# A change to a kernel

A Trainium2 kernel in Tile. Each change is traced through the code before it is run; then its result is given, and at the end why.

## The inputs

From the reference program:

~~~python
D_MODEL = 1024
BATCH = 1
SEQ = 256
DEPTH = 2
SGU_CHUNK = 128
SGU_GROUPS = 4
SGU_WIDTH = 512
SGU_GROUP_W = SGU_WIDTH // SGU_GROUPS
SSM_WIDTH = 512
SSM_GROUP = 16
SSM_GROUPS = SSM_WIDTH // SSM_GROUP
SSM_STATE = 64
DT_MIN = 0.001
DT_MAX = 0.1
ATT_HEADS = 8
HEAD_DIM = 64
ATT_WIDTH = ATT_HEADS * HEAD_DIM
MOBA_BLOCK = 256
MOBA_TOPK = 3
Q_CHUNK = 128
N_BRANCH = 3
IN_COLS = 2 * SGU_WIDTH + SSM_WIDTH + 3 * ATT_WIDTH + N_BRANCH * D_MODEL
D_FF = -(-8 * D_MODEL // (3 * 256)) * 256
DN_ALPHA = (2 * DEPTH) ** 0.25
DN_BETA = (8 * DEPTH) ** -0.25
LN_EPS = 1e-5
NEG_INF = -1e30
kernel_name = "gated_hybrid_gmlp_s5_moba_deepnorm"
~~~

The reference program's inputs, by name, type and shape:

~~~text
x: float32 [1, 256, 1024]
w_in: float32 [2, 1024, 6144]
sgu_ln_g: float32 [2, 512]
sgu_ln_b: float32 [2, 512]
sgu_w: float32 [2, 4, 128, 128]
sgu_b: float32 [2, 4, 128]
ssm_lambda_re: float32 [2, 32, 64]
ssm_lambda_im: float32 [2, 32, 64]
ssm_log_dt: float32 [2, 32]
ssm_b_re: float32 [2, 32, 64, 16]
ssm_b_im: float32 [2, 32, 64, 16]
ssm_c_re: float32 [2, 32, 16, 64]
ssm_c_im: float32 [2, 32, 16, 64]
ssm_d: float32 [2, 512]
glu_w: float32 [2, 512, 512]
glu_b: float32 [2, 512]
w_branch_a: float32 [2, 512, 1024]
w_branch_b: float32 [2, 512, 1024]
w_branch_c: float32 [2, 512, 1024]
w_out: float32 [2, 1024, 1024]
ln1_g: float32 [2, 1024]
ln1_b: float32 [2, 1024]
ffn_w1: float32 [2, 1024, 2816]
ffn_w3: float32 [2, 1024, 2816]
ffn_w2: float32 [2, 2816, 1024]
ln2_g: float32 [2, 1024]
ln2_b: float32 [2, 1024]
~~~

## The kernel

This version passes the check below. Parts that the changes do not touch are left out, as marked.

~~~python
import math
from contextlib import ExitStack
import concourse.bass as bass
import concourse.tile as tile
from concourse import mybir
from concourse._compat import with_exitstack
from concourse.masks import make_identity
F32 = mybir.dt.float32
F32R = mybir.dt.float32r
I32 = mybir.dt.int32
AF = mybir.ActivationFunctionType
OP = mybir.AluOpType
AX = mybir.AxisListType
P = 128
D = 1024
S = 256
DEPTH = 2
KD = D // P
FFT = 22
ALPHA = (2 * DEPTH) ** 0.25
EPS = 1e-5
GC = 0.044715
GS = math.sqrt(2.0 / math.pi)
BIG = 2.56e32
LC, NCH = 8, 32
SSM_AT = (38.0, 17.0)
W2_STEP = (3, 2, 2, 2, 2, 2, 2, 1, 2)
RAW, NSP, LOOK = 3, 7, 4
TGB = 5
SHIFT = {"0am4": 0.75, "0an4": 0.75, "0as1": 1, "0as7": -0.25, "0at1": 0.25, "0at4": 0.75, "0at5": -1, "0av4": 0.75, "0bc7": 0.75, "0bt0": 0.75, "0cc0": -0.25, "0cc1": -0.25, "0cc2": -0.25, "0cc3": -0.25, "0tab0": 0.5, "0tab1": 0.5, "0tab2": 0.5, "0tab3": 0.5, "0tab4": 0.5, "0tab5": 0.5, "0tab6": 0.5, "0tab7": 2.0, "0ut0": -0.5, "0ut1": -0.5, "1an0": -0.75, "1an1": -0.75, "1an3": -0.75, "1an4": -0.75, "1an5": -0.75, "1an6": -0.75, "1an7": -0.75, "1at0": 0.25, "1at1": 0.25, "1at2": 0.25, "1at3": 0.25, "1at4": 0.25, "1at5": 0.25, "1at6": 0.25, "1at7": -0.25, "1av0": 0.25, "1av1": 0.25, "1av2": -0.25, "1av4": 0.25, "1av5": 0.25, "1av6": 0.25, "1av7": 0.25, "1scc": 0.75, "1sd0": 0.75, "1sd1": 0.75, "1si1": -0.5, "1sm0": 0.75, "1sm1": 0.75, "1ss0": 0.75, "1ss1": 0.75, "1ut0": -0.25, "1ut1": -0.25, "1yg": 0.75, "1yo": 1.25, "1yp0": 0.75, "1yp1": 0.75, "1zs": 0.75}
ATT_AT, ATT_STEP = 24.5, 3.75
ASB = 2
def piece_plan():
    plan = []
    plan += [("in_as", 2560, q) for q in range(4)]
    plan += [("in_as", 1024, q) for q in range(4)]
    plan += [("in_as", 512, q) for q in range(4)]
    plan += [("in_ws", P * m, 0) for m in range(4)]
    plan += [("in_ws", 2048 + P * m, 0) for m in range(4)]
    plan += [("in_ws", 1536 + P * m, 0) for m in range(4)]
    for b in (0, 2):
        if b == 2:
            plan += [("in_as", 3072 + D, q) for q in range(4)]
        for c in range(2):
            plan += [("in_as", 3072 + b * D + 512 * c, q) for q in range(4)]
            plan += [("br" + "abc"[b], 512 * c, q) for q in range(2)]
    plan += [("in_as", 3072 + D + 512, q) for q in range(2)]
    plan += [("glu", m, 0) for m in range(2)]
    plan += [("in_as", 3072 + D + 512, q) for q in range(2, 4)]
    plan += [("brb", 512 * c, q) for c in range(2) for q in range(2)]
    plan += [("out", 512 * c, q) for c in range(2) for q in range(4)]
    plan += [("w1as", 0, q) for q in range(4)] + [("w3as", 0, q) for q in range(4)]
    done = 0
    for i in range(9):
        m = 4 + 2 * i
        plan += [("w1", m, 0), ("w1", m + 1, 0), ("w3", m, 0), ("w3", m + 1, 0)]
        plan += [("w2", kk, 0) for kk in range(done, done + W2_STEP[i])]
        done += W2_STEP[i]
    plan += [("w2", kk, 0) for kk in range(done, FFT)]
    return plan
PLAN = piece_plan()
NPC = len(PLAN)
class Weights:
    def __init__(self, nc, pool, wts):
        self.nc, self.pool, self.wts = nc, pool, wts
        self.n = DEPTH * NPC
        self.raw, self.split = {}, {}
        self.nr = self.ns = self.at = self.fin = 0
    def load(self, upto):
        while self.nr < min(upto, self.n):
            t = self.pool.tile([P, 1024], F32, tag="raw", name=f"raw{self.nr}", bufs=RAW)
            for c in self.parts(self.nr):
                self.nc.sync.dma_start(t[:, c], self.wts[self.nr][:, c])
            self.raw[self.nr] = t
            self.nr += 1
    def parts(self, i):
        return [slice(0, 512), slice(512, 1024)] if i == 0 else [slice(0, 1024)]
    def advance(self):
        nc = self.nc
        while self.ns < min(self.at + LOOK, self.fin + NSP, self.n):
            i = self.ns
            self.load(i + 1)
            t = self.raw.pop(i)
            hi = self.pool.tile([P, 1024], F32R, tag="whi", name=f"whi{i}", bufs=NSP)
            lo = self.pool.tile([P, 1024], F32R, tag="wlo", name=f"wlo{i}", bufs=NSP)
            for p in self.parts(i):
                nc.scalar.activation(hi[:, p], t[:, p], AF.Copy)
                nc.vector.tensor_tensor(lo[:, p], t[:, p], hi[:, p].bitcast(F32), OP.subtract)
            self.split[i] = (hi, lo)
            self.ns += 1
            self.load(i + 1 + RAW)
    def get(self, what):
        assert PLAN[self.at % NPC][0] == what, (PLAN[self.at % NPC], what)
        self.at += 1
        self.advance()
        return self.split.pop(self.at - 1)
    def finish(self):
        self.fin += 1
        self.advance()
class Flow:
    def __init__(self):
        self.pos, self.n, self.events = 0.0, 0, []
    def at(self, t, f):
        self.events.append((t, self.n, f))
        self.n += 1
    def after(self, d, f):
        self.at(self.pos + d, f)
    def tick(self, d=0.5):
        self.pos += d
        while True:
            due = [e for e in self.events if e[0] <= self.pos + 1e-9]
            if not due:
                return
            e = min(due, key=lambda e: e[:2])
            self.events.remove(e)
            e[2]()
@with_exitstack
def tile_hybrid_trunk(ctx: ExitStack, tc: tile.TileContext, x, xt, wts, prm, sbc, sgw, sgb, lng, sgl, out):
    nc = tc.nc
    V, A, G, T_ = nc.vector, nc.scalar, nc.gpsimd, nc.tensor
    cp = ctx.enter_context(tc.tile_pool(name="cp", bufs=1))
    wp = ctx.enter_context(tc.tile_pool(name="wp", bufs=1))
    sp = ctx.enter_context(tc.tile_pool(name="sp", bufs=1))
    psum = ctx.enter_context(tc.tile_pool(name="psum", bufs=1, space=bass.MemoryType.PSUM))
    ctx.enter_context(tc.manual_schedule())
    def work(tag, shape=(P, 512), name=None, bufs=2):
        return sp.tile(list(shape), F32, tag=tag, name=name or tag, bufs=bufs)
    banks = list(range(8))
    def bank(name):
        n = banks.pop(0)
        return psum.tile([P, 512], F32, tag=f"b{n}", name=name), lambda: banks.append(n)
    W = Weights(nc, wp, wts)
    fl = Flow()
    tick, after = fl.tick, fl.after
    prs = sp.tile([P, 56 * DEPTH], F32, tag="as", name="prs", bufs=ASB)
    xT = cp.tile([P, 2, KD, S], F32R, name="xT")
    xres = [None, None]
    ident = cp.tile([P, P], F32, name="ident")
    dist = cp.tile([P, 384], F32, name="dist")
    mhalf = cp.tile([P, 1], F32, name="mhalf")
    xtmp = [sp.tile([P, 1024], F32, tag=n, name=f"xt{t}") for t, n in enumerate(("kT", "qT"))]
    def load_xt(t, h):
        nc.sync.dma_start(xtmp[t][:, 512 * h:512 * h + 512], xt[t][:, 512 * h:512 * h + 512])
    load_xt(0, 0)
    W.load(1)
    load_xt(1, 0)
    nc.sync.dma_start(prs, prm)
    W.load(2)
    load_xt(0, 1)
    load_xt(1, 1)
    W.load(RAW)
    def split_x(src, t, k0, n=4):
        hi = xT[:, 0, k0:k0 + n, t * P:(t + 1) * P]
        A.activation(hi, src, AF.Copy)
        V.tensor_tensor(xT[:, 1, k0:k0 + n, t * P:(t + 1) * P], src, hi.bitcast(F32), OP.subtract)
    def x_first(t, h):
        split_x(xtmp[t].rearrange("p (k s) -> p k s", k=8)[:, 4 * h:4 * h + 4, :], t, 4 * h)
# ... lines 158 to 160 left out
    for n in range(17):
        T_.matmul(wb[:, 0:S], wz[:, 0:P].bitcast(F32R), wz.bitcast(F32R), start=True, stop=True, skip_group_check=True)
    wdone()
    make_identity(nc, ident)
    G.iota(dist[:, 0:128], pattern=[[-1, 128]], base=0, channel_multiplier=1, allow_small_or_imprecise_dtypes=True)
    G.iota(dist[:, 128:384], pattern=[[-1, 256]], base=128, channel_multiplier=1, allow_small_or_imprecise_dtypes=True)
    G.affine_select(dist[:, 0:128], dist[:, 0:128], pattern=[[-1, 128]], compare_op=OP.is_ge, fill=BIG,
                    base=0, channel_multiplier=1)
# ... lines 169 to 171 left out
    qsc = cp.tile([P, 4], F32, name="qsc")
    for h in range(8):
        G.memset(qsc[64 * (h % 2):64 * (h % 2) + 64, h // 2:h // 2 + 1], -0.125 * 2.0 ** (h + 1))
    NS = DEPTH * 16
    par = {n: cp.tile([P, NS], F32, name="par_" + n) for n in ("r", "c", "s", "cr", "ci", "r8", "c8", "s8")}
    d_half = cp.tile([P, 4 * DEPTH], F32, name="d_half")
    gb_half = cp.tile([P, 4 * DEPTH], F32, name="gb_half")
    ops = []
    def ssm_params():
# ... lines 181 to 183 left out
        E = [V]
        def ts(o, i, s1, op0, s2=None, op1=None):
            e = E[0]
            if s2 is None:
                ops.append(lambda: e.tensor_scalar(o, i, s1, None, op0))
            else:
                ops.append(lambda: e.tensor_scalar(o, i, s1, s2, op0, op1))
        def tt(*a):
            e = E[0]
            ops.append(lambda: e.tensor_tensor(*a))
        def stt(*a):
            e = E[0]
            ops.append(lambda: e.scalar_tensor_tensor(*a))
        ta, tb, td, te, dt, th, em, sn, cn, ua, ub = (free.pop() for _ in range(11))
        ti = free.pop().bitcast(I32)
        magic = 12582912.0
        def horner(o, z, cs):
            ts(o, z, cs[0], OP.mult)
            for c in cs[1:]:
                stt(o, o, c, z, OP.add, OP.mult)
        def exp_parts(z):
            ts(ta, z, 89.0, OP.min, -104.0, OP.max)
            ts(tb, ta, 1.0 / math.log(2.0), OP.mult, magic, OP.add)
            ts(tb, tb, magic, OP.subtract)
            stt(ta, tb, -0.693359375, ta, OP.mult, OP.add)
            stt(ta, tb, 2.12194440e-4, ta, OP.mult, OP.add)
            horner(em, ta, [1.0 / math.factorial(k) for k in range(8, 0, -1)])
            ts(tb, tb, 128.0, OP.min, -127.0, OP.max)
            ts(ti, tb, 127.0, OP.add, 8388608.0, OP.mult)
            return ti.bitcast(F32)
        two = exp_parts(ldt)
        stt(dt, em, 1.0, two, OP.add, OP.mult)
# ... lines 216 to 220 left out
        tt(em, em, two, OP.mult)
        stt(em, two, 1.0, em, OP.subtract, OP.add)
        n1 = len(ops)
        ts(ua, th, 0.5, OP.mult)
        ts(ub, ua, 1.0 / math.pi, OP.mult, magic, OP.add)
        ts(ub, ub, magic, OP.subtract)
        for c in (3.140625, 9.67502593994140625e-4, 1.509957990978376432e-7):
            stt(ua, ub, -c, ua, OP.mult, OP.add)
# ... lines 229 to 254 left out
        tt(tb, em, lim, OP.mult)
        tt(ta, ta, tb, OP.subtract)
        tt(par["ci"], ta, te, OP.mult)
        tt(ta, par["r"], par["r"], OP.mult)
# ... lines 259 to 261 left out
        for co, so in ((tb, td), (te, em), (par["c8"], par["s8"])):
# ... lines 263 to 265 left out
            c, s = co, so
        ops.append(lambda: A.activation(d_half, prs[:, 3 * NS:3 * NS + 8], AF.Copy, scale=0.5))
        ops.append(lambda: A.activation(gb_half, prs[:, 3 * NS + 8:3 * NS + 16], AF.Copy, scale=0.5))
    ssm_params()
    def run_ops(n):
        for f in ops[:n]:
            f()
        del ops[:n]
    def mm(o, l, r, start, stop):
        T_.matmul(o, l, r, start=start, stop=stop, skip_group_check=True)
    def mm3(o, wh, wl, ah, al, start, stop, w_moves):
        prods = ((wh, ah), (wh, al), (wl, ah))
        for n, (w, a) in enumerate(prods):
            l, r = (a, w) if w_moves else (w, a)
            mm(o, l, r, start and n == 0, stop and n == 2)
    def act_mm(what, lhs, ktiles, evac, name, ev=1.0):
        npc = ktiles // 2
        outs, pcs = [None, None], []
        def go(q, t):
# ... lines 285 to 290 left out
            for kk in range(2):
                k = 2 * q + kk
                mm3(o, h[:, 512 * kk:512 * kk + 512], l[:, 512 * kk:512 * kk + 512],
                    lhs(0, k, t), lhs(1, k, t), k == 0, k == ktiles - 1, True)
            if q == npc - 1:
                after((ev[t] if isinstance(ev, (tuple, list)) else ev) + SHIFT.get(f"{fl.layer}e{name}", 0),
                      lambda: evac(t, *outs[t]))
            if t == 1:
                W.finish()
            tick()
        return go
    def act_stationary(what, lhs, ktiles, evac, name="pa", ev=1.0, mid=None):
        go = act_mm(what, lhs, ktiles, evac, name, ev)
        for q in range(ktiles // 2):
            if mid and q == ktiles // 4:
                mid()
            for t in range(2):
                go(q, t)
    def tile_by_tile(go, hooks={}):
        for t in range(2):
            for q in range(4):
                hooks.get((q, t), lambda: None)()
                go(q, t)
    def x_lhs(part, k, t):
        return xT[:, part, k, t * P:(t + 1) * P]
    def w_stationary(what, o):
        h, l = W.get(what)
        for k in range(KD):
            mm3(o, h[:, P * k:P * k + P], l[:, P * k:P * k + P], xT[:, 0, k, :], xT[:, 1, k, :],
                k == 0, k == KD - 1, False)
            if k == 3:
                tick()
        W.finish()
        tick()
    def ws_pair(what, name):
        b, done = bank(name)
        b = b.rearrange("p (m s) -> p m s", m=2)
        for m in range(2):
            w_stationary(what, b[:, m, :])
        return b, done
    def gelu2(o, src, half=False, then=None, done=None, d=0.5):
        shp = list(src.shape)
        q = work("gq", name="gq", bufs=3)[:, :math.prod(shp[1:])]
        if len(shp) == 3:
            q = q.rearrange("p (a b) -> p a b", a=shp[1])
        A.activation(q, src, AF.Square, scale=math.sqrt(GC * (4 if half else 1)))
        def f1():
            V.scalar_tensor_tensor(q, q, 1.0, src, OP.add, OP.mult)
            A.activation(q, q, AF.Tanh, scale=GS * (2 if half else 1))
            after(d, f2)
        def f2():
            V.scalar_tensor_tensor(o, q, 1.0, src, OP.add, OP.mult)
            if done:
                done()
            if then:
                after(d, then)
        after(d, f1)
    def rstd_of(st, eps):
        mv = sp.tile([P, 2], F32, tag="mv", name="mv", bufs=2)
        V.bn_aggr(mv, st)
        ve = sp.tile([P, 1], F32, tag="ve", name="ve", bufs=2)
        G.tensor_scalar(ve, mv[:, 1:2], eps, None, OP.add)
        rs = sp.tile([P, 1], F32, tag="rs", name="rs", bufs=2)
        G.tensor_tensor(rs, ve, mhalf, OP.pow)
        return mv[:, 0:1], rs
    lns = {}
    def ln_half(t, h, ps):
        c = slice(512 * h, 512 * h + 512)
        if h == 0:
            lns[t] = sp.tile([P, 2, 6], F32, tag="bst4", name="bst4", bufs=2)
        V.scalar_tensor_tensor(xres[t][:, c], xres[t][:, c], ALPHA, ps, OP.mult, OP.add)
        V.bn_stats(lns[t][:, h, :], xres[t][:, c])
    def ln_fin(t, gb, store=None, last=False):
        y = xres[t]
        mu, rs = rstd_of(lns.pop(t), EPS)
        cs = [slice(512 * h, 512 * h + 512) for h in range(2)]
        for c in cs:
            V.scalar_tensor_tensor(y[:, c], y[:, c], mu, gb[0][:, c], OP.subtract, OP.mult)
        for n, c in enumerate(cs):
            V.scalar_tensor_tensor(y[:, c], y[:, c], rs, gb[1][:, c], OP.mult, OP.add)
            if store is not None:
                (nc.sync, nc.scalar if last else nc.sync)[n % 2].dma_start(store[t][:, c], y[:, c])
    def tr4(src, name):
        b, done = bank(name)
        b = b.rearrange("p (k s) -> p k s", k=4)
        for k in range(4):
            T_.transpose(b[:, k, :], src[:, P * k:P * k + P], ident)
        return b, done
    def x_transpose(t, h):
        b, done = tr4(xres[t][:, 512 * h:512 * h + 512], "xtp")
        split_x(b, t, 4 * h)
        done()
    def split(hi, lo, src, scale=None):
        if scale is None:
            A.activation(hi, src, AF.Copy)
            V.tensor_tensor(lo, src, hi.bitcast(F32), OP.subtract)
        else:
            A.activation(hi, src, AF.Copy, scale=scale)
            V.scalar_tensor_tensor(lo, src, scale, hi.bitcast(F32), OP.mult, OP.subtract)
    def bcast(dst, src, n):
        nc.sync.dma_start(dst, bass.AP(tensor=src.tensor, offset=src.offset, ap=[[0, P], [1, n]]))
    def br_tiles(name):
        return [sp.tile([P, 4, S], F32R, tag="br" + s, name=name + s, bufs=2) for s in "hl"]
    def ssm_load(l):
        bst = work("tg", name="bst", bufs=TGB).rearrange("p (c i h) -> p c i h", c=2, i=16)
        nc.sync.dma_start(bst.rearrange("p c i h -> p (c i h)"), sbc[l, 0])
        cst = work("tg", name="cst", bufs=TGB).rearrange("p (c i h) -> p c i h", c=2, i=16)
        nc.sync.dma_start(cst.rearrange("p c i h -> p (c i h)"), sbc[l, 1])
        return bst, cst
    def doubling(E, view, tm, n, m_end):
        todo = []
        def step(m):
            k = min(m, m_end - m)
            cm = view[:, 0:1, :, m - 1:m].to_broadcast([P, 2, n, k])
            sm = view[:, 1:2, :, m - 1:m].to_broadcast([P, 2, n, k])
            nw = view[:, :, :, m:m + k]
            t = work("gq", (P, 512), name="tmt", bufs=3) if tm is None else tm
            u = t[:, :n * 2 * k].rearrange("p (c i t) -> p c i t", i=n, c=2)
            E.tensor_tensor(u, view[:, :, :, 0:k], sm, OP.mult)
            E.tensor_tensor(nw, view[:, :, :, 0:k], cm, OP.mult)
            E.tensor_tensor(nw[:, 0], nw[:, 0], u[:, 1], OP.subtract)
            E.tensor_tensor(nw[:, 1], nw[:, 1], u[:, 0], OP.add)
        m = 1
        while m < m_end:
            todo.append(lambda m=m: step(m))
            m *= 2
        return todo
    def ssm_prep(l, put, t0, tb, c0, dc, b0, db, lag, lt):
        lc = slice(16 * l, 16 * l + 16)
        bst, cst = ssm_load(l) if l else (None, None)
        st = {}
        def load():
            nonlocal bst, cst
            bst, cst = ssm_load(l)
        def scale_c():
            for c, f in enumerate((0.5, -0.5)):
                A.activation(cch[c][:, :, 0:16], cst[:, c], AF.Copy, scale=f)
        def bbar(c):
            if c == 0:
                st["bu"] = work("tg", (P, 2, 16, 16), name="bu", bufs=TGB)
            bu, bq = st["bu"], work("gq", (P, 2, 16, 16), name="bq", bufs=3)
            bc = {n: par[n][:, lc].unsqueeze(2).to_broadcast([P, 16, 16]) for n in ("cr", "ci")}
            V.tensor_tensor(bq[:, 0], bst[:, 0], bc["cr" if c == 0 else "ci"], OP.mult)
            V.tensor_tensor(bq[:, 1], bst[:, 1], bc["ci" if c == 0 else "cr"], OP.mult)
            V.tensor_tensor(bu[:, c], bq[:, 0], bq[:, 1], OP.subtract if c == 0 else OP.add)
            if c == 1:
                bb = st["bb"] = sp.tile([P, 2, 16, 32], F32, tag="zf", name="bb")
                G.memset(bb, 0.0)
                for q in range(2):
                    pr = slice(64 * q, 64 * q + 64)
                    A.activation(bb[pr, :, :, 16 * q:16 * q + 16], bu[pr], AF.Copy)
        def tables():
            tm = work("as", (P, 288), name="tml", bufs=ASB)
            todo = []
            for c, n in enumerate(("c", "s")):
                todo.append(lambda c=c, n=n: V.tensor_tensor(lam[:, c, :, 1:2], par[n][:, lc].unsqueeze(2),
                                                             par["r"][:, lc].unsqueeze(2), OP.mult))
            todo += doubling(V, lam[:, :, :, 1:9], tm, 16, 8)
            return todo
        def frame():
            todo = []
            for c, n in enumerate(("c8", "s8")):
                todo.append(lambda c=c, n=n: V.tensor_copy(tabv[:, c, :, 0:1], par[n][:, lc].unsqueeze(2)))
            todo += doubling(V, tabv, None, 16, NCH)
            todo.append(lambda: V.tensor_copy(decv[:, :, 1:], par["r8"][:, lc].unsqueeze(2)
                                              .to_broadcast([P, 16, NCH - 1])))
            return todo
        def cmul(o_re, o_im, x_re, x_im, y_re, y_im, tm, conj):
            return [lambda: (V.tensor_tensor(o_re, x_re, y_re, OP.mult), V.tensor_tensor(tm, x_im, y_im, OP.mult)),
                    lambda: (V.tensor_tensor(o_re, o_re, tm, OP.add if conj else OP.subtract),
                             V.tensor_tensor(o_im, x_im, y_re, OP.mult)),
                    lambda: (V.tensor_tensor(tm, x_re, y_im, OP.mult),
                             V.tensor_tensor(o_im, o_im, tm, OP.subtract if conj else OP.add))]
        def b_chunk(c):
            ii = slice(2 * c, 2 * c + 2)
            bt = sp.tile([P, 2, 2, LC, 16], F32, tag="ss", name="bct", bufs=2)
            o = st["bct", c] = [bt[:, k] for k in range(2)]
            tm = work("sv", (P, 2, LC, 16), name="tmb")
            x = [st["bu"][:, k, ii].unsqueeze(2).to_broadcast([P, 2, LC, 16]) for k in range(2)]
            y = [lam[:, k, ii, LC - 1::-1].unsqueeze(3).to_broadcast([P, 2, LC, 16]) for k in range(2)]
            for n, f in enumerate(cmul(o[0], o[1], x[0], x[1], y[0], y[1], tm, False)):
                after(db / 3 * n, f)
        def b_transpose(c):
            o = st.pop(("bct", c))
            b, done = bank("btp")
            b = b.rearrange("p (i c m) -> p i c m", i=2, c=2)
            for k in range(2):
                for i in range(2):
                    T_.transpose(b[:, i, k], o[k][:, i].rearrange("p t c -> p (t c)"), ident)
            after(0.5, lambda: (A.activation(bch[:, 2 * c:2 * c + 2], b, AF.Copy), done()))
        def c_chunk(c):
            ii = slice(4 * c, 4 * c + 4)
            tm = work("gq", (P, 4, LC, 16), name="tmc", bufs=3)
            x = [cch[k][:, ii, 0:16].unsqueeze(2).to_broadcast([P, 4, LC, 16]) for k in range(2)]
            y = [lam[:, k, ii, 1:LC + 1].unsqueeze(3).to_broadcast([P, 4, LC, 16]) for k in range(2)]
            o = [cch[k][:, ii, 16:].rearrange("p i (t c) -> p i t c", c=16) for k in range(2)]
            for n, f in enumerate(cmul(o[0], o[1], x[0], x[1], y[0], y[1], tm, True)):
                after(dc / 3 * n, f)
        def response():
            b, done = bank("kch")
            for n in range(16):
                j, g = divmod(n, 4)
                o = b[32 * g:32 * g + 32, P * j:P * j + P]
                for k in range(2):
                    T_.matmul(o, st["bb"][:, k, n, :], cch[k][:, n, 0:P], start=j == 0 and k == 0, stop=k == 1,
                              skip_group_check=True, tile_position=(0, 32 * g))
            def f():
                kk = work("gq", (P, P, 4), name="kk", bufs=3)
                A.activation(kk, b.rearrange("p (j m) -> p m j", j=4), AF.Copy)
                done()
                for j in range(4):
                    V.scalar_tensor_tensor(kk[:, 0:16, j], diag, d_half[:, 4 * l + j:4 * l + j + 1], kk[:, 0:16, j],
                                           OP.mult, OP.add)
                kd = k_dram.rearrange("h (g r) -> g h r", g=8)
                for g in range(8):
                    nc.sync.dma_start(kd[g], kk[16 * g:16 * g + 16].rearrange("p m j -> p (m j)"))
            after(1.0, f)
        def response_load(t):
            nc.sync.dma_start(tch[16 * t:16 * t + 16, :, 64 * t:4 * P],
                              k_dram.rearrange("h (g m) -> h g m", g=8)[:, :, 0:4 * P - 64 * t])
        def at(t, f, key):
            put(t + SHIFT.get(str(l) + key, 0), f)
        if l == 0:
            put(2.0, load)
        at(t0 - 1.5, scale_c, "scc")
        for n, f in enumerate(tables()):
            at(t0 + 0.25 * n, f, "lam")
# ... lines 518 to 521 left out
        for c in range(2):
            at(c0 + dc * c + 0.5 * dc, lambda c=c: bbar(c), f"bb{c}")
        for c in range(8):
            at(b0 + db * c, lambda c=c: b_chunk(c), f"bc{c}")
# ... lines 526 to 530 left out
    dram = ctx.enter_context(tc.tile_pool(name="dram", bufs=1, space=bass.MemoryType.DRAM))
    u_dram = dram.tile([S, 512], F32, name="ud")
    z_dram = dram.tile([S, 512], F32, name="zd")
    k_dram = dram.tile([16, 32 * P], F32, name="kd")
    keep = [dram.tile([P, D], F32, name=f"keep{t}") for t in range(2)]
    outs = [out[t * P:(t + 1) * P] for t in range(2)]
    tab = cp.tile([P, 2, 16 * NCH], F32, name="tab")
    tabv = tab.rearrange("p c (i n) -> p c i n", i=16)
    dec = cp.tile([P, 16 * NCH], F32, name="dec")
    decv = dec.rearrange("p (i n) -> p i n", i=16)
    lam = cp.tile([P, 2, 16, LC + 1], F32, name="lam")
    bch = cp.tile([P, 16, 2, P], F32, name="bch")
    cch = [cp.tile([P, 16, P + 16], F32, name="cch" + s) for s in "ri"]
    tch = cp.tile([P, 8, 4 * P], F32, name="tch")
    tchv = tch.rearrange("p g (m j) -> p g m j", j=4)
    uch = cp.tile([P, 8, 4, NCH], F32, name="uch")
    diag = cp.tile([P, 16], F32, name="diag")
# ... lines 548 to 553 left out
    x_first(0, 0)
    W.at = 1 - LOOK
    W.advance()
    x_first(1, 0)
# ... lines 558 to 563 left out
    W.at = 0
    for i in range(20):
        fl.at(0.5 * i, lambda: run_ops(5))
    for l in range(DEPTH):
# ... lines 568 to 570 left out
        def at(t, f, key=""):
            fl.at(base + t + SHIFT.get(str(l) + key, 0), f)
        sg = {}
        def load_sg():
            for n, src in (("g", sgl[l, 0]), ("b", sgl[l, 1]), ("s", sgb[l])):
                sg[n] = work("tg", name="sg_" + n, bufs=TGB)
                bcast(sg[n], src, 512)
            sg["w"] = sp.tile([P, 4, P], F32, tag="wtr", name="wtr")
            nc.sync.dma_start(sg["w"], sgw[l])
            after(2.0, lambda: G.affine_select(sg["w"], sg["w"], pattern=[[0, 4], [1, P]], compare_op=OP.is_ge,
                                               fill=0.0, base=0, channel_multiplier=-1))
        at(12.0, load_sg, "lsg")
        pvy, pvy_done = bank("pvy")
        vt = [sp.tile([P, 512], F32, tag=f"vt{t}", name=f"vt{t}") for t in range(2)]
        def v_evac(t, b, done):
            A.activation(vt[t], b, AF.Copy)
            done()
# ... lines 588 to 592 left out
        ut = [sp.tile([P, 512], F32, tag="brh", name=f"ut{t}", bufs=2) for t in range(2)]
        def u_evac(t, b, done):
            A.activation(ut[t], b, AF.Copy)
            done()
            after(0.5, lambda: nc.sync.dma_start(u_dram[P * t:P * t + P, :], ut[t]))
        act_stationary("in_as", x_lhs, KD, u_evac, name="pu", ev=0.5)
        def by_chunk(d):
            return d.rearrange("(n t) (g r) -> g n t r", t=LC, g=4)
        xch = []
        def u_load():
            xch.append(sp.tile([P, LC, P], F32, tag="brl", name="xch", bufs=2))
            for g in range(4):
                nc.sync.dma_start(xch[0][32 * g:32 * g + 32], by_chunk(u_dram)[g])
        def u_order():
            x = sp.tile([P, 8, LC, 16], F32, tag="brl", name="xgr", bufs=2)
            for h in range(2):
                A.activation(x[:, 4 * h:4 * h + 4], xch[0][:, :, 64 * h:64 * h + 64]
                             .rearrange("p t (g c) -> p g t c", c=16), AF.Copy)
            xch.append(x)
        def u_turn(h):
            b, done = bank("utp")
            for k in range(4):
                gg = 4 * h + k
                T_.transpose(b[:, P * k:P * k + P], xch[1][:, gg].rearrange("p t c -> p (t c)"), ident)
            after(0.5, lambda: (A.activation(uch[:, 4 * h:4 * h + 4].rearrange("p a g n -> p (a g n)"), b, AF.Copy),
                                done()))
# ... lines 619 to 634 left out
            def f():
                s_ = work("sv", (P, 2, 2, P), name="ssb")
                A.activation(s_, bv, AF.Copy)
                done()
                ss["s", h] = s_
            after(0.5, f)
        def s_turn(h):
            s_ = ss.pop(("s", h))
            b, done = bank("pst")
            for k in range(2):
                for j2 in range(2):
                    T_.transpose(b[:, 256 * k + P * j2:256 * k + P * j2 + P], s_[:, j2, k], ident)
            ss["t", h] = b.rearrange("p (c m) -> p c m", c=2), done
        def rotate(src, h):
            a = sp.tile([P, 2, 2, 256], F32, tag="zf", name="rot")
            V.tensor_tensor(a, src.unsqueeze(1).to_broadcast([P, 2, 2, 256]),
                            tab[:, :, 256 * h:256 * h + 256].unsqueeze(2).to_broadcast([P, 2, 2, 256]), OP.mult)
            return a
        def s_demod(h):
            b, done = ss.pop(("t", h))
            a = rotate(b, h)
            done()
            v = ss["v", h] = work("sv", (P, 2, 256), name="vch")
            V.tensor_tensor(v[:, 0], a[:, 0, 0], a[:, 1, 1], OP.add)
            V.tensor_tensor(v[:, 1], a[:, 0, 1], a[:, 1, 0], OP.subtract)
        def s_scan(h, c):
            v = ss["v", h]
            if c == 0:
                ss["w", h] = work("sg", (P, 2, 256), name="wch", bufs=1)
            V.tensor_tensor_scan(ss["w", h][:, c], dec[:, 256 * h:256 * h + 256], v[:, c], 0.0, OP.mult, OP.add)
        def s_mod(h):
            if h == 0:
                for c in range(2):
                    ss["S", c] = sp.tile([P, 16, NCH + 1], F32, tag="ss", name="sst", bufs=2)
                    G.memset(ss["S", c][:, :, 0:1], 0.0)
            a = rotate(ss["w", h], h)
            o = [ss["S", c][:, 8 * h:8 * h + 8, 1:] for c in range(2)]
            av = a.rearrange("p k c (i n) -> p k c i n", i=8)
            V.tensor_tensor(o[0], av[:, 0, 0], av[:, 1, 1], OP.subtract)
            V.tensor_tensor(o[1], av[:, 0, 1], av[:, 1, 0], OP.add)
        def y_own():
            for q in range(2):
                b, done = bank(f"pyc{q}")
                ss["y", q] = b.rearrange("p (t j c) -> p t j c", t=LC, j=4), b, done
                for j in range(4):
                    for g in range(4):
                        T_.matmul(ss["y", q][0][32 * g:32 * g + 32, :, j], uch[:, 4 * q + j, g, :],
                                  tchv[:, 2 * g + q, :, j], start=j == 0, stop=False, skip_group_check=True,
                                  tile_position=(0, 32 * g))
        def y_past(h):
            for j in (2 * h, 2 * h + 1):
                for c in range(2):
                    for g in range(4):
                        for q in range(2):
                            qs = slice(64 * q, 64 * q + 64)
                            T_.matmul(ss["y", q][0][32 * g:32 * g + 32, :, j],
                                      ss["S", c][qs, 4 * j + g, 0:NCH], cch[c][qs, 4 * j + g, 16:], start=False,
                                      stop=c == 1, skip_group_check=True, tile_position=(64 * q, 32 * g))
        def y_gelu():
            zs = ss["z"] = sp.tile([P, LC, P], F32, tag="zf", name="zs")
            for q in range(2):
                _, b, done = ss.pop(("y", q))
                gelu2(zs[:, :, 64 * q:64 * q + 64], b.rearrange("p (t m) -> p t m", t=LC), half=True, done=done)
        def z_store():
            for g in range(4):
                nc.sync.dma_start(by_chunk(z_dram)[g], ss["z"][32 * g:32 * g + 32])
        zt = []
        zf = []
        def z_load():
            for t in range(2):
                ss["zk", t] = work("sv", (P, 512), name="ztk")
                nc.sync.dma_start(ss["zk", t], z_dram[P * t:P * t + P, :])
        def z_turn(t):
            if not zt:
                zt.extend(br_tiles("z"))
                zf.append(sp.tile([P, 4, S], F32, tag="zf", name="zf"))
            b, done = tr4(ss.pop(("zk", t)), "ztp")
            tcs = slice(t * P, t * P + P)
            def f():
                split(zt[0][:, :, tcs], zt[1][:, :, tcs], b)
                A.activation(zf[0][:, :, tcs], b, AF.Copy)
                done()
            after(0.5, f)
        t0 = SSM_AT[l]
        for h in range(2):
            at(t0 + 0.5 * h, lambda h=h: s_in(h), f"si{h}")
            at(t0 + 1.5 + 0.5 * h, lambda h=h: s_turn(h), f"st{h}")
            at(t0 + 2.5 + 1.5 * h, lambda h=h: s_demod(h), f"sd{h}")
            for c in range(2):
                at(t0 + 3.0 + 1.5 * h + 0.5 * c, lambda h=h, c=c: s_scan(h, c), f"ss{h}")
            at(t0 + 4.0 + 1.5 * h, lambda h=h: s_mod(h), f"sm{h}")
        at(t0 + 6.0, y_own, "yo")
        at(t0 + 6.5, lambda: y_past(0), "yp0")
        at(t0 + 7.0, lambda: y_past(1), "yp1")
        at(t0 + 7.5, y_gelu, "yg")
        at(t0 + 9.5, z_store, "zs")
        tz = max(t0 + 11.5, 35.5)
        at(tz, z_load, "zl")
        at(tz + 2.5, lambda: z_turn(0), "zt0")
        at(tz + 3.0, lambda: z_turn(1), "zt1")
        vv = sp.tile([P, 2, 512], F32, tag="mrg", name="vv", bufs=2)
        def sg_ln(t):
            y = vv[:, t, :]
            st = sp.tile([P, 2, 6], F32, tag="bst", name="bst", bufs=2)
            V.bn_stats(st[:, 0, :], y)
            mu, rs = rstd_of(st[:, 0:1, :], 4 * EPS)
            nm = sp.tile([P, 1], F32, tag="nm", name="nm", bufs=2)
            G.tensor_scalar(nm, mu, rs, -1.0, OP.mult, OP.mult)
            def f():
                A.activation(y, y, AF.Identity, bias=nm, scale=rs)
                after(0.5, lambda: V.tensor_tensor(y, y, sg["g"], OP.mult))
                after(1.0, lambda: V.tensor_tensor(y, y, sg["b"], OP.add))
            after(2.0, f)
        act_stationary("in_as", x_lhs, KD, lambda t, b, done: gelu2(vv[:, t, :], b, then=lambda: sg_ln(t), done=done), ev=1.0)
        uu = sp.tile([P, 4, S], F32, tag="mrg", name="uu", bufs=2)
# ... lines 750 to 753 left out
        def sgu_mix(t, d):
            b, done = bank("pmx")
            b = b.rearrange("p (g t) -> p g t", g=4)
            for g in range(4):
                T_.matmul(b[:, g, :], vv[:, t, P * g:P * g + P], sg["w"][:, g, :], start=True, stop=True,
                          skip_group_check=True)
            def f():
                tm = work("gq", (P, 4, P), name="sgm", bufs=3)
                V.tensor_tensor(tm, b, sg["s"].rearrange("p (g t) -> p g t", g=4), OP.add)
                done()
                tcs = slice(t * P, t * P + P)
                V.scalar_tensor_tensor(tm, uu[:, :, tcs], 0.5, tm, OP.mult, OP.mult)
                after(1.0, lambda: split(bra[0][:, :, tcs], bra[1][:, :, tcs], tm))
            after(d, f)
        at(20.75, lambda: sgu_mix(0, 1.0), "mx0")
        at(21.25, lambda: sgu_mix(1, 0.5), "mx1")
        kT = sp.tile([P, 4, S], F32, tag="kT", name="kT")
        qT = None
        for n, sc in enumerate((1.0, 0.125)):
            if n == 1:
                qT = sp.tile([P, 4, S], F32, tag="qT", name="qT")
            for m2 in range(2):
                b, done = ws_pair("in_ws", "pkq")
                dst = (kT, qT)[n][:, 2 * m2:2 * m2 + 2, :]
                sc = 1.0 if n == 0 else qsc[:, 2 * m2:2 * m2 + 2]
                def f(b=b, dst=dst, sc=sc, n=n, done=done):
                    for m in range(2):
                        A.activation(dst[:, m], b[:, m], AF.Copy, scale=1.0 if n == 0 else sc[:, m:m + 1])
                    done()
                after(0.5, f)
        brc = []
        at_s = {}
        def att_s(m):
            bs = [bank("pss") for _ in range(2)]
            for cs, t in ((slice(0, 128), 0), (slice(128, 384), 1)):
                for o in range(2):
                    rr = slice(64 * o, 64 * o + 64)
                    T_.matmul(bs[o][0][:, cs], qT[rr, m, P * t:P * t + P], kT[rr, m, 0:P * (t + 1)], start=True,
                              stop=True, skip_group_check=True, tile_position=(64 * o, 0))
            for o in range(2):
                at_s[2 * m + o] = bs[o]
        def att_max(h):
            sc = work("as", (P, 384), bufs=ASB)
            st = sp.tile([P, 3, 2], F32, tag="ast", name="ast", bufs=4)
            seg = [sc[:, 0:128], sc[:, 128:384]]
            b, done = at_s[h]
            for i, (c0, c1) in enumerate(((0, 128), (128, 384))):
                V.tensor_tensor_reduce(seg[i], b[:, c0:c1], dist[:, c0:c1], 2.0 ** -(h + 1), 3e38, OP.add, OP.min,
                                       st[:, 0, i:i + 1])
            done()
            for i in range(2):
                A.activation(seg[i], seg[i], AF.Exp, bias=st[:, 0, i:i + 1], scale=-1.0, accum_out=st[:, 1, i:i + 1])
            at_s[h] = sc, st, seg
        def att_norm(h):
            sc, st, seg = at_s[h]
            V.reciprocal(st[:, 2], st[:, 1])
            for i in range(2):
                A.activation(seg[i], seg[i], AF.Copy, scale=st[:, 2, i:i + 1])
        def att_t(h):
            sc = at_s.pop(h)[0]
            b, done = bank("ppt")
            for i in range(3):
                T_.transpose(b[:, P * i:P * i + P], sc[:, P * i:P * i + P], ident)
            pt = work("at", (P, 384), bufs=2)
            A.activation(pt, b[:, 0:384], AF.Copy)
            done()
            at_s[h] = pt
        def att_v(m):
            po = pvy[:, 0:S]
            for cs, t, c0 in ((slice(0, 256), 0, 0), (slice(256, 384), 1, 128)):
                for o in range(2):
                    h = 2 * m + o
                    T_.matmul(po[64 * o:64 * o + 64, c0:256], vt[t][:, 64 * h:64 * h + 64], at_s[h][:, cs],
                              start=t == 0, stop=t == 1, skip_group_check=True, tile_position=(0, 64 * o))
            if not brc:
                brc.extend(br_tiles("brc"))
            after(0.5, lambda: split(brc[0][:, m, :], brc[1][:, m, :], po))
        for m in range(4):
            t0 = ATT_AT + ATT_STEP * m
            at(t0, lambda m=m: att_s(m), f"as{m}")
            for o in range(2):
                h = 2 * m + o
                at(t0 + 1.0 + 0.75 * o, lambda h=h: att_max(h), f"am{h}")
                at(t0 + 2.25 + 0.75 * o, lambda h=h: att_norm(h), f"an{h}")
                at(t0 + 4.0 + 0.75 * o, lambda h=h: att_t(h), f"at{h}")
            at(t0 + 6.0, lambda m=m: att_v(m), f"av{m}")
        def load_x():
            for t in range(2):
                xres[t] = sp.tile([P, D], F32, tag=("kT", "qT")[t], name=f"xres{t}")
                nc.sync.dma_start(xres[t], x[t] if l == 0 else keep[t])
        at(ATT_AT + ATT_STEP * 3 + 8, load_x, "lx")
        merged = []
        def gates(c, mid=None):
            tg = [None, None]
            def evac(t, b, done):
                tg[t] = work("tg", name=f"tg{t}", bufs=TGB)
                A.activation(tg[t], b, AF.Tanh, scale=0.5)
                done()
            act_stationary("in_as", x_lhs, KD, evac, "pg", 2.0, mid)
            return tg
        def merge(t, c, tg, ps, done, first):
            cc = slice(512 * c, 512 * c + 512)
            if first:
                V.scalar_tensor_tensor(merged[t][:, cc], tg, 1.0, ps, OP.add, OP.mult)
                done()
            else:
                V.scalar_tensor_tensor(tg, tg, 1.0, ps, OP.add, OP.mult)
                done()
                G.tensor_tensor(merged[t][:, cc], merged[t][:, cc], tg, OP.add)
        def br_lhs(br):
            return lambda part, k, t: br[part][:, k, t * P:(t + 1) * P]
        for n, (b, br) in enumerate((("a", bra), ("c", brc))):
            if n == 1:
                tgb = [gates(0)]
            for c in range(2):
                tg = gates(c)
                if n == c == 0:
                    merged = [sp.tile([P, D], F32, tag="mrg", name=f"mg{t}", bufs=2) for t in range(2)]
# ... lines 872 to 874 left out
        def glu_evac(b, m2):
            t = work("gq", (P, 2, S), name="gl", bufs=3)
            for m in range(2):
                mi = 2 * m2 + m
                A.activation(t[:, m], b[:, m], AF.Tanh, scale=0.5, bias=gb_half[:, 4 * l + mi:4 * l + mi + 1])
            mc = slice(2 * m2, 2 * m2 + 2)
            V.scalar_tensor_tensor(t, t, 1.0, zf[0][:, mc, :], OP.add, OP.mult)
            split(brb[0][:, mc, :], brb[1][:, mc, :], t, 0.5)
        def glu():
            for m2 in range(2):
# ... lines 885 to 897 left out
        def m_transpose(t, h):
            b, done = tr4(merged[t][:, 512 * h:512 * h + 512], "mtp")
            ks, tcs = slice(4 * h, 4 * h + 4), slice(t * P, t * P + P)
            split(xT[:, 0, ks, tcs], xT[:, 1, ks, tcs], b, 0.5)
            done()
        pvy_done()
        pcs = []
        def branch_b(t, c):
            o, done = bank(f"pbb{t}{c}")
            for q in range(2):
# ... lines 908 to 910 left out
                for kk in range(2):
                    k = 2 * q + kk
                    cs = slice(512 * kk, 512 * kk + 512)
                    mm3(o, h_[:, cs], l_[:, cs], brb[0][:, k, t * P:(t + 1) * P],
                        brb[1][:, k, t * P:(t + 1) * P], k == 0, k == 3, True)
                if t == 1:
                    W.finish()
# ... lines 918 to 927 left out
        def load_gb(gb, n):
            for i in range(2):
                gb.append(sp.tile([P, D], F32, tag="mrg", name=f"ln{n}{i}", bufs=2))
                bcast(gb[i], lng[l, n, i], D)
        def out_mid():
            m_transpose(1, 0)
            m_transpose(1, 1)
            load_gb(gb1, 0)
        def out_evac(c):
            def evac(t, b, done):
                ln_half(t, c, b)
                done()
                if c == 1:
                    ln_fin(t, gb1)
            return evac
        tile_by_tile(act_mm("out", x_lhs, KD, out_evac(0), "po", 1.0), {(3, 0): out_mid})
        tile_by_tile(act_mm("out", x_lhs, KD, out_evac(1), "po", (0.0, 1.0)),
# ... lines 945 to 947 left out
        def swi(o, p1, done1, p3, done3, then):
            t = work("sg", name="swt", bufs=1)
            if len(p1.shape) == 3:
                t = t.rearrange("p (a b) -> p a b", a=p1.shape[1])
            A.activation(t, p1, AF.Tanh, scale=0.5)
            def f():
                V.scalar_tensor_tensor(t, t, 1.0, p1, OP.add, OP.mult)
                done1()
                V.tensor_tensor(o, t, p3, OP.mult)
                done3()
                after(0.5, then)
            after(0.5, f)
# ... lines 960 to 964 left out
        def h_first(t, *p3):
            hh = work("sv", name="hh", bufs=2)
            def tr():
                b, done = tr4(hh, "htp")
                tcs = slice(t * P, t * P + P)
                after(0.5, lambda: (split(h0[0][:, :, tcs], h0[1][:, :, tcs], b, 0.5), done()))
            swi(hh, *p1[t], *p3, lambda: after(1.0, tr))
# ... lines 972 to 984 left out
        def w2_part(kk, t, c, pc):
            if kk == 0:
                a2[t, c] = bank(f"f{t}{c}")
            tiles, i = hT[kk]
            cs = slice(512 * c, 512 * c + 512)
            mm3(a2[t, c][0], pc[0][:, cs], pc[1][:, cs], tiles[0][:, i, t * P:(t + 1) * P],
                tiles[1][:, i, t * P:(t + 1) * P], kk == 0, kk == FFT - 1, True)
# ... lines 992 to 1031 left out
_ARGS = ["x", "xt", "wts", "prm", "sbc", "sgw", "sgb", "lng", "sgl"]
# ... lines 1033 to 1040 left out
    wts = np.empty((DEPTH * NPC, P, 1024), f)
    n = 0
    def act_st(w, c, q):
        return w[256 * q:256 * q + 256, c:c + 512].reshape(2, P, 512).transpose(1, 0, 2).reshape(P, 1024)
    def w_st(w, c):
        return w[:, c:c + P].reshape(-1, P, P).transpose(1, 0, 2).reshape(P, -1)
# ... lines 1047 to 1067 left out
    def pairs(z):
        z = z.reshape((DEPTH, 4, 2, 4, 64) + z.shape[3:])
        z = z.transpose((2, 4, 0, 3, 1) + tuple(range(5, z.ndim)))
        return z.reshape((P, DEPTH, 16) + z.shape[5:])
    def states(z):
        return pairs(z).reshape(P, DEPTH * 16)
    def chans(z):
        return z.reshape(DEPTH, 4, P).transpose(2, 0, 1).reshape(P, DEPTH * 4)
# ... lines 1076 to 1088 left out
def kernel(**inputs):
# ... lines 1090 to 1094 left out
    data = layout(inputs)
    arrays, args = {}, []
    for name in _ARGS:
        v = data[name]
        arrays[f"in_{name}_dram"] = v
        args.append(nc.dram_tensor(f"in_{name}_dram", v.shape, _mybir.dt.from_np(v.dtype), kind="ExternalInput").ap())
    args.append(nc.dram_tensor("out_0_dram", (S, D), _mybir.dt.float32, kind="ExternalOutput").ap())
# ... lines 1102 to 1106 left out
~~~

## The check

Each version is built for the chip and then run in the instruction-level simulator with its race detector on. The run must end, and the outputs must be finite and agree with the reference within bounds. A version can fail by a data race, a semaphore race, a deadlock, NaN or inf, wrong values, a read of memory that it has not written, or a refusal by the build. The simulator fills memory that was never written with NaN and refuses most reads of bytes that still belong to an earlier tile. Tile gives a tile its slot at its first write; tiles of one tag take their slots in the order in which the code first writes them, while other ready work may be reordered; a deadlock over slots is found when the kernel is built.

## Change 1, to the kernel above

~~~diff
--- before.py
+++ after.py
@@ -25,7 +25,8 @@
 LC, NCH = 8, 32
 SSM_AT = (38.0, 17.0)
 W2_STEP = (3, 2, 2, 2, 2, 2, 2, 1, 2)
-RAW, NSP, LOOK = 3, 7, 4
+RAW, NHI, NLO, LOOK, AHEAD = 4, 7, 6, 4, 1
+ADDED = frozenset(range(14, 44, 2))
 TGB = 5
 SHIFT = {"0am4": 0.75, "0an4": 0.75, "0as1": 1, "0as7": -0.25, "0at1": 0.25, "0at4": 0.75, "0at5": -1, "0av4": 0.75, "0bc7": 0.75, "0bt0": 0.75, "0cc0": -0.25, "0cc1": -0.25, "0cc2": -0.25, "0cc3": -0.25, "0tab0": 0.5, "0tab1": 0.5, "0tab2": 0.5, "0tab3": 0.5, "0tab4": 0.5, "0tab5": 0.5, "0tab6": 0.5, "0tab7": 2.0, "0ut0": -0.5, "0ut1": -0.5, "1an0": -0.75, "1an1": -0.75, "1an3": -0.75, "1an4": -0.75, "1an5": -0.75, "1an6": -0.75, "1an7": -0.75, "1at0": 0.25, "1at1": 0.25, "1at2": 0.25, "1at3": 0.25, "1at4": 0.25, "1at5": 0.25, "1at6": 0.25, "1at7": -0.25, "1av0": 0.25, "1av1": 0.25, "1av2": -0.25, "1av4": 0.25, "1av5": 0.25, "1av6": 0.25, "1av7": 0.25, "1scc": 0.75, "1sd0": 0.75, "1sd1": 0.75, "1si1": -0.5, "1sm0": 0.75, "1sm1": 0.75, "1ss0": 0.75, "1ss1": 0.75, "1ut0": -0.25, "1ut1": -0.25, "1yg": 0.75, "1yo": 1.25, "1yp0": 0.75, "1yp1": 0.75, "1zs": 0.75}
 ATT_AT, ATT_STEP = 24.5, 3.75
@@ -64,8 +65,8 @@
     def __init__(self, nc, pool, wts):
         self.nc, self.pool, self.wts = nc, pool, wts
         self.n = DEPTH * NPC
-        self.raw, self.split = {}, {}
-        self.nr = self.ns = self.at = self.fin = 0
+        self.raw, self.hi, self.split = {}, {}, {}
+        self.nr = self.nh = self.ns = self.at = self.fin = 0
     def load(self, upto):
         while self.nr < min(upto, self.n):
             t = self.pool.tile([P, 1024], F32, tag="raw", name=f"raw{self.nr}", bufs=RAW)
@@ -75,20 +76,38 @@
             self.nr += 1
     def parts(self, i):
         return [slice(0, 512), slice(512, 1024)] if i == 0 else [slice(0, 1024)]
+    def low(self, i):
+        return self.pool.tile([P, 1024], F32R, tag="wlo", name=f"wlo{i}", bufs=NLO)
+    def make_hi(self):
+        nc, i = self.nc, self.nh
+        self.load(i + 1)
+        t = self.raw[i]
+        hi = self.hi[i] = self.pool.tile([P, 1024], F32R, tag="whi", name=f"whi{i}", bufs=NHI)
+        for p in self.parts(i):
+            nc.scalar.activation(hi[:, p], t[:, p], AF.Copy)
+        self.nh += 1
+    def make_lo(self):
+        nc, i = self.nc, self.ns
+        t, hi, lo = self.raw.pop(i), self.hi.pop(i), self.low(i)
+        for p in self.parts(i):
+            if i in ADDED:
+                nc.scalar.activation(lo[:, p], hi[:, p].bitcast(F32), AF.Copy, scale=-1.0)
+                nc.gpsimd.dma_start(lo[:, p], self.wts[i][:, p], accum_op=OP.add)
+            else:
+                nc.vector.tensor_tensor(lo[:, p], t[:, p], hi[:, p].bitcast(F32), OP.subtract)
+        self.split[i] = (hi, lo)
+        self.ns += 1
     def advance(self):
-        nc = self.nc
-        while self.ns < min(self.at + LOOK, self.fin + NSP, self.n):
-            i = self.ns
-            self.load(i + 1)
-            t = self.raw.pop(i)
-            hi = self.pool.tile([P, 1024], F32R, tag="whi", name=f"whi{i}", bufs=NSP)
-            lo = self.pool.tile([P, 1024], F32R, tag="wlo", name=f"wlo{i}", bufs=NSP)
-            for p in self.parts(i):
-                nc.scalar.activation(hi[:, p], t[:, p], AF.Copy)
-                nc.vector.tensor_tensor(lo[:, p], t[:, p], hi[:, p].bitcast(F32), OP.subtract)
-            self.split[i] = (hi, lo)
-            self.ns += 1
-            self.load(i + 1 + RAW)
+        while True:
+            if self.nh < min(self.at + LOOK + AHEAD, self.ns + AHEAD, self.fin + NHI, self.n):
+                self.make_hi()
+            elif self.ns < min(self.at + LOOK, self.nh, self.fin + NLO):
+                self.make_lo()
+            elif self.nh == self.ns and self.nh < min(self.at + LOOK, self.fin + NHI, self.n):
+                self.make_hi()
+            else:
+                break
+            self.load(self.ns + RAW)
     def get(self, what):
         assert PLAN[self.at % NPC][0] == what, (PLAN[self.at % NPC], what)
         self.at += 1
@@ -336,8 +355,8 @@
         A.activation(q, src, AF.Square, scale=math.sqrt(GC * (4 if half else 1)))
         def f1():
             V.scalar_tensor_tensor(q, q, 1.0, src, OP.add, OP.mult)
-            A.activation(q, q, AF.Tanh, scale=GS * (2 if half else 1))
-            after(d, f2)
+            after(0.5, lambda: A.activation(q, q, AF.Tanh, scale=GS * (2 if half else 1)))
+            after(d + 0.5, f2)
         def f2():
             V.scalar_tensor_tensor(o, q, 1.0, src, OP.add, OP.mult)
             if done:
@@ -438,7 +457,7 @@
                 G.memset(bb, 0.0)
                 for q in range(2):
                     pr = slice(64 * q, 64 * q + 64)
-                    A.activation(bb[pr, :, :, 16 * q:16 * q + 16], bu[pr], AF.Copy)
+                    after(0.5 + 0.5 * q, lambda q=q, pr=pr: A.activation(bb[pr, :, :, 16 * q:16 * q + 16], bu[pr], AF.Copy))
         def tables():
             tm = work("as", (P, 288), name="tml", bufs=ASB)
             todo = []
@@ -801,14 +820,19 @@
                 V.tensor_tensor_reduce(seg[i], b[:, c0:c1], dist[:, c0:c1], 2.0 ** -(h + 1), 3e38, OP.add, OP.min,
                                        st[:, 0, i:i + 1])
             done()
-            for i in range(2):
-                A.activation(seg[i], seg[i], AF.Exp, bias=st[:, 0, i:i + 1], scale=-1.0, accum_out=st[:, 1, i:i + 1])
             at_s[h] = sc, st, seg
+            def f():
+                for i in range(2):
+                    A.activation(seg[i], seg[i], AF.Exp, bias=st[:, 0, i:i + 1], scale=-1.0,
+                                 accum_out=st[:, 1, i:i + 1])
+            after(0.5, f)
         def att_norm(h):
             sc, st, seg = at_s[h]
             V.reciprocal(st[:, 2], st[:, 1])
-            for i in range(2):
-                A.activation(seg[i], seg[i], AF.Copy, scale=st[:, 2, i:i + 1])
+            def f():
+                for i in range(2):
+                    A.activation(seg[i], seg[i], AF.Copy, scale=st[:, 2, i:i + 1])
+            after(0.25, f)
         def att_t(h):
             sc = at_s.pop(h)[0]
             b, done = bank("ppt")
~~~

### Trace

1. The diff, hunk by hunk.
 - Constants: `RAW` 3→4 and `NSP` 7 becomes `NHI` 7 and `NLO` 6, with `AHEAD` 1. `ADDED` is the even numbers 14 to 42. Tags `raw`, `whi`, `wlo`.
 - `Weights`: the high and low halves get separate counters `nh` and `ns`. For pieces in `ADDED`, the low half becomes `-hi` on ScalarE plus an accumulating DMA from `wts[i]`.
 - `gelu2`: Tanh comes 0.5 later, and `f2` comes at `d + 0.5`. Tag `gq`, and the release of a PSUM bank.
 - `bbar`: the two copies into `bb` are deferred to 0.5 and 1.0. Tags `zf`, `tg`.
 - `att_max`: the two Exp, which also write `st[:, 1]`, are deferred by 0.5. Tags `as`, `ast`.
 - `att_norm`: the two scaling copies are deferred by 0.25. The reciprocal stays in place.

2. Space. A raw, hi or lo tile is 1024 × 4 = 4096 bytes per partition. `raw` grows by 4096 and `wlo` shrinks by 4096, so the sum is unchanged.

3. Does the new `advance` overrun a slot or hand out a missing piece?
 - First trip, `W.at = -3`: `nh=0 < min(2, 1, 7)` makes hi 0. `self.load(self.ns + RAW)` asks for raw 0..3, which fit four slots. Then `ns=0 < min(1, 1, 6)` makes lo 0, and load(5) places raw 4 over raw 0, whose hi and lo reads are already written. Then `nh=1 < min(2, 2, 7)` makes hi 1, and the loop breaks.
 - First `get`, `at=1`, `fin=0`: lo goes up to `min(5, 6)=5` and hi to 6. Piece 0 is present.
 - Middle trip, `fin=20`, `at=21`: lo stops at 25, hi at 26. Lo 24 takes the slot of lo 18 and hi 25 that of hi 18, both finished.
 - In `tile_by_tile`, four pieces are taken before the first finish: `at=fin+4` needs `ns ≥ fin+4`, within `fin+6`.
 - Last trip: `self.n` bounds `nh`, and `nh` bounds `ns`.
 - Lines 992 to 1031, which hold the last w2 uses, are left out, so the number held there cannot be counted. The printed uses close on `self.fin + NLO`.

4. The accumulating DMA. `nc.scalar.activation(lo, hi, scale=-1.0)` writes every byte of lo first, then `nc.gpsimd.dma_start(lo[:, p], self.wts[i][:, p], accum_op=OP.add)` adds the DRAM weights.
 - The sum is w − hi, the same value as the subtraction.
 - The Trainium skill's "DMA: Bandwidth & Descriptors" page says accumulate and cast belong to GpSimd's queue, and that a float32r destination counts as a cast. This DMA is on that queue. Whether the two may be joined in one DMA the Trainium skill does not say.
 - That page also warns that an accumulate must wait for any other access of its bytes. The ScalarE write, the DMA and the matmul reads all name the tile `lo`, so Tile orders them by its semaphores.
 - Raw i is read by hi i only for these pieces, and its slot is reused after that read. No fault is shown here.

5. `gelu2`, for the v branch. The t=0 evacuation falls at 12.0 in the layer. Square is at 12.0, the multiply at 12.5, Tanh at 13.0 and `f2` at 13.5. `sg_ln` follows at 14.0, its activation at 16.0, and the last add at 17.0. For t=1 the end is 17.5, and `sgu_mix` begins at 20.75, so the values are ready. A `gq` tile now lives 0.5 longer; the start times of the ssm_prep tiles that share the tag are in left-out lines, so that overlap cannot be counted.

6. `bbar`. The copies use `q=q, pr=pr`, so the loop variables are bound. Their reader is `response`, which also needs the last `c_chunk`; the calls that place both are left out. The printed lines show no reader ahead of the copies.

7. Attention, layer 0. Does Exp still come before the reciprocal that reads `st[:, 1]`?
 - Head 0: `att_max` at 24.5 + 1.0 = 25.5, Exp at 26.0, `att_norm` at 24.5 + 2.25 = 26.75. In order.
 - Head 4, both shifted by 0.75: `att_max` at 33.75 runs at tick 34.0, Exp at 34.5, `att_norm` at 35.0. In order.
 - Head 5: Exp at 34.5, `att_norm` at 35.0, scaling due at 35.25 and run at 35.5. `att_t` is at 32.0 + 4.75 − 1 = 35.75. In order.

8. Attention, layer 1. `SHIFT` holds `"1an0": -0.75` and no `1am0`.
 - Head 0: `att_max` is due at 25.5. Its `after(0.5, f)` places Exp at `pos + 0.5`, which is 26.0 at the earliest.
 - `att_norm` is due at 24.5 + 2.25 − 0.75 = 26.0.
 - Which runs first at 26.0? `tick` takes `min(due, key=lambda e: e[:2])`, that is, time and then registration number. `att_norm` was registered by `at(...)` when the layer's attention was laid out; Exp is registered only while `att_max` runs, so its number is larger. `att_norm` runs first.
 - Could a different `base` or tick grid rescue it? The left-out line sets `base`, yet `att_max` cannot run before base + 25.5, so Exp is never due before base + 26.0, and a tie goes to `att_norm`. The order holds for every grid.

9. What that order does. `V.reciprocal(st[:, 2], st[:, 1])` is written into the program before both `accum_out=st[:, 1, i:i + 1]`. The `st` tile is new, from tag `ast` with four slots; only `st[:, 0]` has been written, by `tensor_tensor_reduce`. Nobody has written `st[:, 1]` under this tile. Tile tracks accesses in program order, so it can only order the later Exp after the read; it cannot move the write ahead. The slot carried a layer-0 head's `st`, so those bytes still belong to an earlier tile.

10. Do other heads of layer 1 share it? Head 1: `att_max` at 26.25 and `att_norm` at 27.5 − 0.75 = 26.75, while Exp is due no earlier than 26.75 and loses the tie. Heads 3 to 7 carry the same −0.75. Head 2 has no shift, and on the half-unit grid its Exp at 30.0 precedes `att_norm` at 30.5. The old code issued Exp inside `att_max`, so the same shifts left it ahead of the reciprocal.

11. Weighing. The certain fault is the reciprocal of layer 1, head 0, which reads row sums that Exp has not yet written. Possible but unshown are a refusal of the accumulating float32r DMA and a lack of `gq` slots or banks, either of which would be met during the build. NaN or wrong values would come only if the stale bytes were let through. The forecast is a refused read of bytes that this tile never wrote, in layer 1's first `att_norm`.

Verdict before the run: it reads memory that it has not written, or goes out of bounds (chance of passing: 3 in 100).

### Result

The version read memory that it had not written, or went out of bounds.

~~~text
RuntimeError: Attempt to read data for sbuf tensor ast_5684 (id: 804) accessed memory that's potentially conflicting with
  - ast_1529 (line 816, id: 236)
~~~

## Trying a fix

Steps 8 to 10 found it. The read tensor `ast_5684` is layer 1's `st`, whose `st[:, 1]` `V.reciprocal` reads before the Exp writes it; the bytes still belong to `ast_1529`, the tile that the message puts at line 816.

~~~diff
--- before.py
+++ after.py
@@ -859,5 +859,5 @@
                 h = 2 * m + o
                 at(t0 + 1.0 + 0.75 * o, lambda h=h: att_max(h), f"am{h}")
-                at(t0 + 2.25 + 0.75 * o, lambda h=h: att_norm(h), f"an{h}")
+                at(t0 + 2.25 + 0.5 * l + 0.75 * o, lambda h=h: att_norm(h), f"an{h}")
                 at(t0 + 4.0 + 0.75 * o, lambda h=h: att_t(h), f"at{h}")
             at(t0 + 6.0, lambda m=m: att_v(m), f"av{m}")
~~~

In layer 1 `att_norm` now comes due at least 1.0 after `att_max`. With ticks of 0.5, `att_max` runs under 0.5 late, so its Exp is due first for every head. Head 7 is tightest afterwards: its scaling is due before t0 + 3.5, `att_t` at t0 + 4.5. Layer 0 keeps its times, which head 5 needs. No slot or bank is added. A longer tick in left-out lines, or a later hidden fault, is the remaining risk, and looks small. Chance of passing: 87 in 100.

The patched version passed the check.

The pass confirms the order of Exp and reciprocal for all layer 1 heads, though the patched version was not run on a chip. It cures the fault and keeps every deferral, but delays head 2 as well, which had no "1an" entry and needed none. The forecast's "Head 7 is tightest" is false: head 2's scaling is due before t0 + 3.5 and its `att_t` at t0 + 4.25.

## Why change 1 failed

`tick` takes due events by time and then by registration number, from `min(due, key=lambda e: e[:2])`, so an event registered while another runs loses a tie to one laid out before. Before the change the Exp was issued inside `att_max`, so no negative shift in the table could bring the reciprocal ahead of it.

A chip would be harmed (not run): the reciprocal would take stale bytes as row sums, and the later Exp could not mend the scale.

The trace in hindsight. Step 8 decided it and step 9 drew the unwritten read from it; both hold. The message names neither layer nor reader, but the patch moves only layer 1's `att_norm` and what it issues, and the version then passes, so the refused read was made there. That `ast_1529` belongs to a layer 0 head is likely.

The patched version passes with `ADDED` kept, so the doubts in step 11 about a refused accumulating DMA and a lack of `gq` slots or banks are settled. The piece count at the end of step 3, the `gq` overlap in step 5 and the `response` timing in step 6 rested on left-out lines; the pass shows no fault in them.

To carry over. When work is deferred with `after` inside an event, compare the new due time with every consumer event, each layer's `SHIFT` entry included, and resolve ties by registration number: a consumer registered earlier runs first.
